# A change to a kernel

A Trainium2 kernel in raw Bass. Each change is traced through the code before it is run; then its result is given, and at the end why.

## The inputs

From the reference program:

~~~python
D_MODEL = 1024
BATCH = 1
SEQ = 1024
DEPTH = 2
CHUNK = 64
CONV_WIDTH = 512
CONV_GROUPS = 8
CONV_K = 3
RWKV_WIDTH = 512
RWKV_HEAD = 64
RWKV_HEADS = RWKV_WIDTH // RWKV_HEAD
D_DECAY_LORA = 64
D_AAA_LORA = 64
D_GATE_LORA = 128
A_COLS = 3 * CONV_WIDTH
RWKV_COLS = 3 * RWKV_WIDTH + D_DECAY_LORA + D_AAA_LORA + D_GATE_LORA
EVEN_IN_COLS = A_COLS + RWKV_COLS
EVEN_MIX_WIDTH = CONV_WIDTH + RWKV_WIDTH
N_HEADS = 16
N_KV_HEADS = 2
GROUP = N_HEADS // N_KV_HEADS
HEAD_DIM = 64
WINDOW = 128
WINDOW_CHUNKS = WINDOW // CHUNK
BAND = WINDOW_CHUNKS * CHUNK
QKV_COLS = (N_HEADS + 2 * N_KV_HEADS) * HEAD_DIM
D_FF = 4 * D_MODEL
EPS = 1e-6
LNX_EPS = 64e-5
NEG_INF = -1e30
N_EVEN = (DEPTH + 1) // 2
N_ODD = DEPTH // 2
kernel_name = "hybrid_conv_rwkv7_swa_sink_encoder"
_drawn_inputs = setup_inputs
def setup_inputs(seed: int = 0) -> dict:
    key = jax.random.key(seed)
    ks = jax.random.split(key, 32)
    nrm = lambda k, shape, scale: jax.random.normal(k, shape, jnp.float32) * scale
    d = D_MODEL
    return {
        "x": nrm(ks[0], (BATCH, SEQ, d), 1.0),
        "norm_mix": 1.0 + nrm(ks[1], (DEPTH, d), 0.02),
        "norm_mlp": 1.0 + nrm(ks[2], (DEPTH, d), 0.02),
        "mlp_up": nrm(ks[3], (DEPTH, d, D_FF), d ** -0.5),
        "mlp_down": nrm(ks[4], (DEPTH, D_FF, d), D_FF ** -0.5),
        "w_in_ab": nrm(ks[5], (N_EVEN, d, EVEN_IN_COLS), d ** -0.5),
        "conv_w": nrm(ks[6], (N_EVEN, CONV_K, CONV_WIDTH), CONV_K ** -0.5),
        "shift_mu": jax.random.uniform(ks[7], (N_EVEN, RWKV_COLS), jnp.float32),
        "w0": jax.random.uniform(ks[8], (N_EVEN, RWKV_WIDTH), jnp.float32, -3.0, 1.0),
        "w_decay2": nrm(ks[9], (N_EVEN, D_DECAY_LORA, RWKV_WIDTH), 0.5 * D_DECAY_LORA ** -0.5),
        "a0": nrm(ks[10], (N_EVEN, RWKV_WIDTH), 0.1),
        "w_aaa2": nrm(ks[11], (N_EVEN, D_AAA_LORA, RWKV_WIDTH), 0.5 * D_AAA_LORA ** -0.5),
        "w_gate2": nrm(ks[12], (N_EVEN, D_GATE_LORA, RWKV_WIDTH), D_GATE_LORA ** -0.5),
        "k_k": 0.85 + nrm(ks[13], (N_EVEN, RWKV_WIDTH), 0.05),
        "k_a": 1.0 + nrm(ks[14], (N_EVEN, RWKV_WIDTH), 0.05),
        "r_k": nrm(ks[15], (N_EVEN, RWKV_HEADS, RWKV_HEAD), 0.1),
        "lnx_w": 1.0 + nrm(ks[16], (N_EVEN, RWKV_WIDTH), 0.02),
        "lnx_b": nrm(ks[17], (N_EVEN, RWKV_WIDTH), 0.02),
        "w_out_ab": nrm(ks[18], (N_EVEN, EVEN_MIX_WIDTH, d), EVEN_MIX_WIDTH ** -0.5),
        "w_qkv": nrm(ks[19], (N_ODD, d, QKV_COLS), d ** -0.5),
        "q_gain": 1.0 + nrm(ks[20], (N_ODD, HEAD_DIM), 0.02),
        "k_gain": 1.0 + nrm(ks[21], (N_ODD, HEAD_DIM), 0.02),
        "sinks": nrm(ks[22], (N_ODD, N_HEADS), 0.5),
        "w_o": nrm(ks[23], (N_ODD, N_HEADS * HEAD_DIM, d), (N_HEADS * HEAD_DIM) ** -0.5),
    }
def setup_inputs(seed=0):
    import zlib
    import numpy as np
    out = dict(_drawn_inputs(seed))
    spreads = {}
    factors = {'w_decay2': 3.162,
     'a0': 3.376,
     'k_k': 8.0,
     'k_a': 3.184,
     'lnx_w': 8.0,
     'lnx_b': 8.0,
     'q_gain': 8.0,
     'k_gain': 8.0,
     'sinks': 4.662}
    for name, (base, spread) in spreads.items():
        noise = np.random.default_rng([zlib.crc32(name.encode()), seed]).standard_normal(out[name].shape)
        drawn = base * np.exp(spread * noise) if base else spread * noise
        out[name] = __import__('jax').numpy.asarray(drawn.astype(out[name].dtype))
    for name, factor in factors.items():
        out[name] = (out[name] * factor).astype(out[name].dtype)
    return out
~~~

## The kernel

This version passes the check below. Parts that the changes do not touch are left out, as marked.

~~~python
from contextlib import ExitStack
import numpy as np
import concourse.bass as bass
from concourse import mybir
from concourse.alu_op_type import AluOpType as ALU
ACT = mybir.ActivationFunctionType
AXX = mybir.AxisListType.X
F32 = mybir.dt.float32
F32R = mybir.dt.float32r
P = 128
D = 1024
S = 1024
KD = D // P
HALF = 512
NT = S // P
RH = 64
NP_ = 4
KAPPA = 0.6065306597126334
EPS = 1e-6
LNX_EPS = 64e-5
LEVELS = 6
MASKED = 4
NQ, NKV = 16, 2
WIN = 192
GF = 4
NG = 4096 // P // GF
C_ID, C_BLK, C_ONE, C_MU, C_MX, C_M0, C_RST, C_DIST = 0, 128, 256, 384, 640, 1408, 1536, 2048
C_I32 = C_M0 + 32
C_END = C_DIST + 2 * WIN
V_MIX, V_MLP, V_MU, V_W0, V_A0, V_KK, V_KA, V_RK, V_LW, V_LB, V_CW, V_QG, V_KG = (
    0, 16, 32, 46, 50, 54, 58, 62, 66, 70, 74, 86, 87)
V_ROWS = 88
V_QS = 88
STAGE = {"in": (0, 0), "out": (26, 26), "mlp0": (34, 34), "qkv": (98, 130), "wo": (108, 140),
         "mlp1": (116, 148)}
A_END = 148 + 96
N_EARLY = 15
N_LATE = 5
H_FILL = {"in": 0, "out": 1, "mlp0": 2, "qkv": 3, "wo": 4, "mlp1": 5}
# ... lines 40 to 59 left out
    seen = (key // RH == row // RH) | (key // RH == row // RH + 1)
# ... lines 61 to 64 left out
def hybrid_trunk(nc, x, norm_mix, norm_mlp, mlp_up, mlp_down, w_in_ab, conv_w, shift_mu, w0,
                 w_decay2, a0, w_aaa2, w_gate2, k_k, k_a, r_k, lnx_w, lnx_b, w_out_ab, w_qkv,
                 q_gain, k_gain, sinks, w_o, consts, out):
    ya_dram = nc.dram_tensor("ya_spill", (4, P, S), F32).ap()
    base = 16512
    def at(name, shape, kb, dt=F32):
        return nc.alloc_sbuf_tensor_at(name, [P] + shape, dt, offset=base + int(kb * 1024))
    X = at("residual", [KD, S], 0)
    Hh = at("h_hi", [KD, S], 32, F32R)
    Hl = at("h_lo", [KD, S], 64, F32R)
    WR = at("w_raw", [2, 1024], 96)
    WH = at("w_hi", [2, 1024], 104, F32R)
    WL = at("w_lo", [2, 1024], 112, F32R)
    ACh = at("mlp_hi", [GF, S], 120, F32R)
    ACl = at("mlp_lo", [GF, S], 136, F32R)
    RKV = at("rkv", [12, S], 120)
    WA = at("decay_aaa_in", [S], 168)
    GL = at("gate_in", [S], 172)
# ... lines 83 to 85 left out
    CON = at("constants", [C_END], 189)
    LOR = at("lora_w", [3, 4 * P], 197)
    VT = at("vectors", [96], 203)
    SNK = at("sink_cols", [NQ], 203.375)
    NSNK = at("minus_sinks", [NQ], 203.4375)
    T6 = at("prep_t6", [4, P], 203.5)
    GS = at("decay_ends", [2, 2, 4], 205.5)
    GSR = at("decay_ends_raw", [2, 4], 205.625)
    T7 = at("prep_t7", [4, P], 205.75)
    NR = at("key_norms", [2 * NP_], 188.84375)
    VR = at("group_norms", [2 * NP_], 188.875)
    RI = at("rms_inverse", [S], 203.5)
    SSQ = at("sum_squares", [NT], 188.625)
    RIV = at("rms_inverse_tokens", [2 * NT], 188.6875)
    XIN = at("x_in_tile", [4, KD, P], 120)
    VROW = at("vector_rows", [P], 136)
    T0, T1, T2, T3, T4, T5 = (at(f"prep_t{n}", [4, P], 32 + 2 * n) for n in range(6))
    TIC = at("diag_inv", [8, 32], 44)
    TTC = at("diag_inv_t", [8, 32], 45)
    YLC = at("diag_y", [8, 32], 46)
    MTC = at("diag_mt", [8, 32], 47)
    TOK = at("token_major", [3, 4 * P], 48)
    MTRB = at("mt_rb", [8, 2, P], 56)
    ARBK = at("a_r_b_k_dec", [2, 4, 4, P], 64)
    XLC = at("diag_x", [MASKED, 8, 32], 176)
    NTRK = at("nt_rk", [8, 2, P], 80)
    TIT = at("tri_inv_t", [8, P], 88)
    ZZ = at("z_part", [4 * P], 92)
    UU = at("u_part", [4 * P], 94)
    Y5 = at("half_y", [8, RH], 108)
    TI5 = at("half_inv", [8, RH], 110)
    SQO = at("head_squares", [4, P], 116)
    BON = at("bonus", [2, 4, P], 180)
    SP_ = at("state_in", [4, P], 186)
    GG = at("decay_to_next", [4], 188)
    Q = at("q_then_o", [KD, S], 120)
    K2 = at("k_zero_padded", [NKV, 2, S + RH], 152)
    VP = at("v_padded", [S + 2 * RH], 169.5)
    QR = at("head_roots", [2 * NT], 188.75)
    SQ = at("squares", [S], 198.5)
    QST = at("q_tile", [2, KD, P], 32)
    VST = at("v_window", [2, 2, P], 43)
    VTOK = at("v_token_major", [9, P], 190.5)
    PP = at("probs", [2, NQ, WIN], 50)
    PTA = at("probs_t_a", [NQ, P], 74)
    PTB = at("probs_t_b", [NQ, P], 82)
    STA = at("softmax_stats", [2, 6, NQ], 90)
    with ExitStack() as ctx:
        PS = ctx.enter_context(nc.psum_tensor("ps", [P, 8, HALF], F32))
        def sem(name):
            return ctx.enter_context(nc.semaphore(name))
# ... lines 137 to 149 left out
        def waited(engine, name):
            engine.sem_inc(seq[name], 1)
# ... lines 152 to 154 left out
        def vb(row, n=4, m=P):
            return VT[:, row:row + n].unsqueeze(2).to_broadcast([P, n, m])
        def over(ap, n):
            return ap.unsqueeze(1).to_broadcast([P, n, ap.shape[1]])
        def acc(a_slot, half=None):
            return (PS[:, 2 * a_slot:2 * a_slot + 2, :] if half is None
                    else PS[:, 2 * a_slot + half, :])
        def acc2(a_slot):
            return acc(a_slot).rearrange("p b n -> p (b n)")
# ... lines 164 to 169 left out
        def load_unit(sp, slot, u, src, k=8):
            sp.wait_ge(w_lo, u + 1)
            sp.dma_start(WR[:, slot].rearrange("p (k n) -> p k n", k=k), src).then_inc(w_load[slot], 16)
        def split_hi(act, slot, n, need):
            act.wait_ge(w_load[slot], 16 * n + 16)
            act.wait_ge(acc_done, need)
            nc.scalar.copy(WH[:, slot], WR[:, slot]).then_inc(w_hi, 1)
        def split_lo(dve, slot, u):
            dve.wait_ge(w_hi, u + 1)
            nc.vector.tensor_tensor(WL[:, slot], WR[:, slot], WH[:, slot].bitcast(F32),
                                    ALU.subtract).then_inc(w_lo, 1)
        def load_stage(sp, name, src, units):
            u0, _ = STAGE[name]
            with sp.Fori(0, units // 2) as i:
                for j in range(2):
                    load_unit(sp, j, u0 + 2 * i + j, src[:, :, bass.ds((2 * i + j) * P, P)])
        def load_mlp(sp, l):
            u0, _ = STAGE[f"mlp{l}"]
            with sp.Fori(0, NG) as g:
                for j in range(4):
                    load_unit(sp, j % 2, u0 + 8 * g + j, wup[l][:, :, bass.ds(g * 512 + j * P, P)])
                for d in range(4):
                    src = wdn[l][bass.ds(g, 1)].rearrange("a p k n -> p (a k) n")
                    load_unit(sp, d % 2, u0 + 8 * g + 4 + d, src[:, :, 256 * d:256 * d + 256], k=4)
# ... lines 194 to 211 left out
        def dense_pe(t, name, units):
            u0, a0_ = STAGE[name]
            fill = H_FILL[name]
            with t.Fori(0, units // 2) as i:
                for j in range(2):
                    product(t, j, j, a0_ // 2 + i, u0 + 2 * i + j, 8, P, 0, Hh, Hl,
                            ready=(h_lo, 8 * fill) if j == 0 else None)
        act_lo = sem("mlp_lo_done")
        out_tr, out_st, out_dma = sem("out_transposed"), sem("out_staged"), [sem("out_dma0"), sem("out_dma1")]
        def out_transposes(t, k):
            chunk_done(t, "end", k)
            t.wait_ge(out_st, k + 1)
            for tile in range(NT):
                m = nc.tensor.transpose(bank(4 + 2 * (k % 2) + tile // 4)[:, tile % 4],
                                        X[:, k, tile * P:tile * P + P], ident)
            m.then_inc(out_tr, 1)
# ... lines 228 to 249 left out
            def group(g, between, after=None):
                for j in range(4):
                    product(t, j % 2, j % 2, a0_ // 2 + 6 * g + j // 2, u0 + 8 * g + j, 8, P, 0,
                            Hh, Hl, ready=(h_lo, 8 * H_FILL[f"mlp{l}"]) if j == 0 else None,
                            between=between if j == 0 else None)
                first_pair(g, after)
                for m in range(2, 8):
                    product(t, m // 2 % 2, m % 2, a0_ // 2 + 6 * g + 2 + m // 2, u0 + 8 * g + 4 + m // 2,
                            GF, 256, P * (m % 2), ACh, ACl, new_unit=m % 2 == 0,
                            between={2: lambda m=m: after(t, m - 1)} if after else None)
# ... lines 260 to 269 left out
        NORMS = {"in": 0, "mlp0": 1, "qkv": 2, "mlp1": 3}
        def chunk_done(engine, name, k):
            a_next = STAGE[name][1] if name in STAGE else A_END
            engine.wait_ge(acc_free[k % 2], (a_next - 8 + k) // 2 + 2)
        def residual_done(engine, name):
            chunk_done(engine, name, KD - 1)
        def norm_pool(pool, name):
            base = 13 * (NORMS[name] - 1)
            TT = nc.gpsimd.tensor_tensor
            for k in range(KD - 1):
                chunk_done(pool, name, k)
                if k:
                    pool.wait_ge(sq_pool, base + 2 * k - 1)
                TT((ST1 if k else ST2)[:, 0:S], X[:, k], X[:, k], ALU.mult).then_inc(sq_pool, 1)
                if k:
                    pool.wait_ge(sq_pool, base + 2 * k)
                    TT(ST2[:, 0:S], ST2[:, 0:S], ST1[:, 0:S], ALU.add).then_inc(sq_pool, 1)
# ... lines 287 to 299 left out
        def rms_root(act, sums):
            nc.scalar.activation(RIV[:, 0:NT], sums, ACT.Sqrt, bias=VT[:, 90:91], scale=1.0 / D).then_inc(rms_done, 1)
        def rms_spread(act, n):
            act.wait_ge(rinv_tr, n + 1)
            nc.scalar.copy(RI[:, :], PS[:, 4:6, :].rearrange("p b n -> p (b n)")).then_inc(ri_done, 1)
        def rms_invert(dve, n):
            dve.wait_ge(rms_done, n + 1)
            nc.vector.reciprocal(RIV[:, 0:NT], RIV[:, 0:NT]).then_inc(rinv_done, 1)
# ... lines 308 to 322 left out
            def sums():
                t.wait_ge(ss_add, n)
                for tile in range(NT):
                    m = nc.tensor.matmul(PS[:, 4, tile:tile + 1], ST2[:, tile * P:tile * P + P], ones[:, 0:1],
                                         start=True, stop=True)
                m.then_inc(ss_tok, 1)
            def spread():
                t.wait_ge(rinv_done, n + 1)
                for tile in range(NT):
                    m = nc.tensor.transpose(bank(4 + tile // 4)[:, tile % 4],
                                            RIV[:, tile:tile + 1].to_broadcast([P, P]), ident)
                m.then_inc(rinv_tr, 1)
            return {5: spread} if name == "in" else {2: sums, 5: spread}
        def bank(n):
            return PS[:, n, :].rearrange("p (a m) -> p a m", m=P)
        def scale_out(dve, dst, slot):
            nc.vector.tensor_tensor(dst, acc2(slot), RI[:, :], ALU.mult).then_inc(acc_free[slot], 1)
        def h_lo_split(dve, f, k, src, pos=None):
            pos = k if pos is None else pos
            dve.wait_ge(h_hi, 8 * f + pos + 1)
            nc.vector.tensor_tensor(Hl[:, k], src, Hh[:, k].bitcast(F32), ALU.subtract).then_inc(h_lo, 1)
        relu_sq, act_hi = sem("relu_squared"), sem("mlp_hi_done")
        def mlp_act(act, l, g, last=False):
# ... lines 346 to 348 left out
            for j in range(8):
                if not (last and j == 7):
                    split_hi(act, (j + 1) % 2, u0 // 2 + 4 * g + (j + 1) // 2, need[j + 1])
                if j < 4:
                    act.wait_ge(acc_free[j % 2], a0_ // 2 + 6 * g + j // 2 + 2)
                    nc.scalar.activation(ST1[:, 0:S], ST0[:, 0:S], ACT.Square).then_inc(relu_sq, 1)
                    act.wait_ge(relu_sq, n + j + 1)
                    nc.scalar.copy(ACh[:, j], ST1[:, 0:S]).then_inc(act_hi, 1)
                if last and j == 5:
                    out_copy(act, 0)
                    out_copy(act, 1)
        def out_copy(act, k):
            j = k % 2
            act.wait_ge(out_tr, k + 1)
            act.wait_ge(out_dma[j], 16 * (k // 2) + 16)
            nc.scalar.copy(OT[:, j].rearrange("p t n -> p (t n)"),
                           PS[:, 4 + 2 * j:6 + 2 * j, :].rearrange("p b n -> p (b n)")).then_inc(out_st, 1)
# ... lines 366 to 383 left out
        def residual_act(act, name, units):
            u0, a0_ = STAGE[name]
            with act.Fori(0, units // 2) as i:
                for j in range(2):
                    split_hi(act, 1 - j, u0 // 2 + i + j, a0_ + 2 * i + j + 2)
        def residual_dve(dve, name, units):
            u0, a0_ = STAGE[name]
            with dve.Fori(0, units // 2) as i:
                for j in range(2):
                    split_lo(dve, 1 - j, u0 + 2 * i + j + 1)
                    dve.wait_ge(acc_done, a0_ + 2 * i + j + 3)
                    xk = X[:, bass.ds(2 * i + j, 1), :]
                    nc.vector.tensor_tensor(xk, xk, acc2(j).unsqueeze(1), ALU.add).then_inc(acc_free[j], 1)
# ... lines 397 to 400 left out
        def in_act(act):
            def splits(first, end):
                with act.Fori(first, end) as i:
                    for j in range(2):
                        split_hi(act, 1 - j, i + j, 2 * i + j + 2)
            splits(0, 7)
            act.wait_ge(shift_done, 2 + 2)
            nc.scalar.activation(WA[0:RH, :], WA[0:RH, :], ACT.Tanh).then_inc(lora_act, 1)
            nc.scalar.activation(GL[:, :], GL[:, :], ACT.Sigmoid).then_inc(lora_act, 1)
            splits(7, 12)
            split_hi(act, 1, 12, 26)
        def in_dve(dve):
# ... lines 413 to 448 left out
            def rkv_shift(i, j):
                shift(dve, 2 * i + (2 + j), 2 * i + j, j, i + 7, RKV[:, bass.ds(2 * i + j, 1), :])
# ... lines 451 to 455 left out
            for j in range(2):
                rkv_shift(5, j)
        def shift(dve, n, m, slot, half, dst):
            st = (ST0, ST1)[slot]
            dve.wait_ge(acc_done, 2 * half + (slot + 3))
            dve.wait_ge(shift_done, n + 1)
            scale_out(dve, st[:, 1:S + 1], slot)
            dve.wait_ge(acc_free[slot], half + 2)
            nc.vector.tensor_tensor(dst, st[:, 0:S].unsqueeze(1), st[:, 1:S + 1].unsqueeze(1), ALU.subtract)\
                .then_inc(shift_diff, 1)
            dve.wait_ge(shift_diff, n + 1)
            mu = VT[:, bass.ds(V_MU + m, 1)]
            nc.vector.scalar_tensor_tensor(dst, dst, mu, st[:, 1:S + 1].unsqueeze(1), ALU.mult, ALU.add)\
                .then_inc(shift_done, 1)
        class Track:
            def __init__(self, name, steps):
                self.sem, self.steps, self.next = sem(name), steps, 0
            def done(self, instruction, step):
                assert self.steps[self.next] == step, (self.steps[self.next], step)
                self.next = (self.next + 1) % len(self.steps)
                instruction.then_inc(self.sem, 1)
            def wait(self, engine, chunk, step):
                engine.wait_ge(self.sem, len(self.steps) * chunk + (self.steps.index(step) + 1))
        two = (0, 1)
        prep_pool = Track("prep_pool", ["rk", "rk2", "lb"])
        prep_pe = Track("prep_pe", ["zw", "za", "n2", "nt", "bon"])
        prep_act = Track("prep_act", ["sq", "sw", "a", "nrm", "spread", "e1x", "e1", "e2", "g"])
        prep_dve = Track("prep_dve", ["kkr", "zws", "zas", "scan", "mid", "max", "end", "rcp", "d", "dx", "ka", "k2", "kkn",
                                      "a_dec", "k_dec", "b0", "r_dec", "b_dec", "bon"])
        lev_pe = Track("levels_pe", ["diag", "y0", "dt0", "y1", "dt1", "y2", "dt2", "y3", "dt3"])
        lev_act = Track("levels_act", ["y0", "y1", "y2", "y3"])
        lev_dve = Track("levels_dve", ["mtc", "i", "x0", "tt", "ti", "i0", "tt0", "i1", "tt1", "i2", "tt2", "i3", "tt3"])
        lev_pool = Track("levels_pool", ["x"])
        inv_pe = Track("inverse_pe", ["p1_0", "p1_1", "p2_0", "p2_1", "tok1", "tok3", "y4", "tok2", "dtt4", "dt4", "z",
                                      "y5", "dtt5"])
        inv_act = Track("inverse_act", ["tok1", "tok3", "half", "y4", "full", "tok2", "z", "y5"])
        inv_dve = Track("inverse_dve", ["m0", "m1", "n0", "n1", "t4", "tt4_0", "tt4_1", "tt5"])
        st_pe = Track("state_pe", ["u", "o"])
        sums_pe = Track("state_sums_pe", ["s"])
        st_act = Track("state_act", ["o"])
        st_dve = Track("state_dve", ["u", "s1_0", "s1_1", "s2_0", "s2_1"])
        next_dve = Track("next_decay_dve", ["gg"])
        out_pe = Track("out_pe", ["mean", "var", "vt", "gate"])
        out_act = Track("out_act", ["sq", "sd", "spread"])
        out_dve = Track("out_dve", ["d", "rcp", "m1", "m4", "yb"])
        out_pool = Track("out_pool", ["m2"])
        state_zero, blocks_zero = sem("state_zero"), sem("inverse_blocks_zero")
        B_T, B_Y, B_M, B_Z, B_H, B_PREP, B_OUT = 0, 1, (2, 3), 4, 5, 6, 7
        A_, R_, B_, K_ = 0, 1, 2, 3
        TOK_SLOT = {"tok1": (0, B_M[0]), "tok2": (1, B_M[0]), "tok3": (2, B_M[1])}
        def at_start(tile, n):
            return isinstance(tile, int) and tile < n
        def part(c, first):
            return RKV[:, first:first + 4, c * P:c * P + P]
        def quarter(i):
            return slice(32 * i, 32 * i + 32)
        def half_rows(i):
            return slice(RH * i, RH * i + RH)
        def block_bank(n, w):
            return PS[:, n, :].rearrange("p (h m) -> p h m", m=w)
        def by_parity(ap):
            return ap.rearrange("p (j g) m -> p g j m", g=2)
        def diag_const(col, heads=8):
            return over(CON[:, col:col + 32], heads)
        def by_head(ap, cols):
            return (ap.rearrange("p a (g m) -> p (a g) m", m=RH), cols.unsqueeze(2).to_broadcast([P, 2 * NP_, RH]))
        def state_blocks(par):
            return SP_[half_rows(par), :, half_rows(par)]
        def body_pe(t, n):
            inv, state, prep = 0 <= n < NT, n > 0, n + 1 < NT
            c, e = n - 1, n + 1
            s = n % 2
            MM, TR = nc.tensor.matmul, nc.tensor.transpose
            def diag_products(bank_n, left, right):
                for h in range(8):
                    for q in range(4):
                        m = MM(block_bank(bank_n, 32)[quarter(q), h], left[quarter(q), h], right[quarter(q), h],
                               start=True, stop=True)
                return m
            def level_y(k):
                if k:
                    lev_dve.wait(t, n, f"i{k - 1}")
                    lev_pool.wait(t, n, "x")
                else:
                    lev_dve.wait(t, n, "ti")
                lev_pe.done(diag_products(B_Y, XLC[:, k], TIC), f"y{k}")
            def level_dt(k):
                lev_act.wait(t, n, f"y{k}")
                if k:
                    lev_dve.wait(t, n, f"tt{k - 1}")
                lev_pe.done(diag_products(B_T, TTC, YLC), f"dt{k}")
            def row_products(q, b):
                for j in two:
                    for par in two:
                        rows = half_rows(par)
                        m = MM(PS[:, B_M[par], 2 * P * j:2 * P * j + 2 * P].rearrange("p (a m) -> p a m", m=P),
                               ARBK[rows, s, (B_, K_)[q], 2 * b + j], ARBK[rows, s, A_:R_ + 1, 2 * b + j],
                               start=True, stop=True)
                inv_pe.done(m, f"p{q + 1}_{b}")
            def to_tokens(name):
                for p in range(4):
                    src = {"tok1": ARBK[:, s, B_, p], "tok2": ARBK[:, s, K_, p],
                           "tok3": RKV[:, 8 + p, n * P:n * P + P]}[name]
                    m = TR(bank(TOK_SLOT[name][1])[:, p], src, ident)
                inv_pe.done(m, name)
            top, low = half_rows(0), half_rows(1)
            if inv:
                prep_dve.wait(t, n, "b_dec")
                if state:
                    lev_dve.wait(t, c, "tt3")
                    lev_act.wait(t, c, "y3")
                for p in range(4):
# ... lines 568 to 573 left out
            if state:
                inv_act.wait(t, c, "z")
                inv_dve.wait(t, c, "tt5")
                for h in range(8):
# ... lines 578 to 665 left out
            if inv:
                lev_dve.wait(t, n, "i3")
                if prep:
                    prep_dve.wait(t, e, "zas")
                for b in two:
                    q0, q1 = quarter(2 * b), quarter(2 * b + 1)
                    for h in range(8):
                        m = MM(block_bank(B_H, 32)[q1, h], MTRB[q0, h, 0, q1], TIC[q0, h], start=True, stop=True)
                inv_pe.done(m, "y4")
                if state:
                    st_dve.wait(t, c, "s2_1")
                else:
                    t.wait_ge(state_zero, 1)
                for p in range(4):
                    MM(bank(B_Z)[:, p], ARBK[:, s, A_, p], SP_[:, p], start=(p == 0), stop=False, skip_group_check=True)
                inv_act.wait(t, n, "tok1")
                to_tokens("tok2")
                inv_act.wait(t, n, "y4")
                lev_dve.wait(t, n, "tt3")
                for b in two:
                    q0, q1 = quarter(2 * b), quarter(2 * b + 1)
                    for h in range(8):
                        m = MM(block_bank(B_H, 32)[q0, 8 + h], YLC[q1, h], TTC[q1, h], start=True, stop=True)
                inv_pe.done(m, "dtt4")
                q1 = quarter(1)
                for h in range(8):
                    m = MM(block_bank(B_H, 32)[q1, 8 + h], TTC[q1, h], YLC[q1, h], start=True, stop=True)
                inv_pe.done(m, "dt4")
            if prep:
                prep_dve.wait(t, e, "kkn")
                prep_pool.wait(t, e, "rk2")
                prep_pe.done(MM(bank(B_PREP), blk, T7[:, :], start=True, stop=True), "bon")
            if inv:
                inv_act.wait(t, n, "tok3")
                for h in range(8):
                    m = MM(PS[:, B_Z, RH * h:RH * h + RH], NTRK[:, h, 0], TOK[:, 2, RH * h:RH * h + RH],
                           start=False, stop=True, skip_group_check=True)
                inv_pe.done(m, "z")
                inv_act.wait(t, n, "half")
                inv_dve.wait(t, n, "tt4_1")
                for h in range(8):
                    m = MM(block_bank(B_H, RH)[low, h], MTRB[top, h, 0, low], TI5[top, h], start=True, stop=True)
                inv_pe.done(m, "y5")
            if state:
                out_dve.wait(t, c, "m1")
                for p in range(4):
                    m = MM(bank(B_OUT)[:, p], LOR[:, 2, p * P:(p + 1) * P], GL[:, c * P:c * P + P],
                           start=True, stop=True)
                out_pe.done(m, "gate")
            if inv:
                inv_act.wait(t, n, "y5")
                for h in range(8):
                    m = MM(block_bank(B_H, RH)[top, h], Y5[low, h], TIT[low, h, low], start=True, stop=True)
                inv_pe.done(m, "dtt5")
        def body_act(act, n):
            inv, state, prep = 0 <= n < NT, n > 0, n + 1 < NT
            c, e = n - 1, n + 1
            A = nc.scalar.activation
            def level_y(k):
                lev_pe.wait(act, n, f"y{k}")
                lev_act.done(nc.scalar.copy(YLC[:, :], block_bank(B_Y, 32)[:, 0:8]), f"y{k}")
            def tokens(name):
                slot, bank_n = TOK_SLOT[name]
                inv_pe.wait(act, n, name)
                inv_act.done(nc.scalar.copy(TOK[:, slot], PS[:, bank_n]), name)
            if prep:
                prep_dve.wait(act, e, "kkr")
                prep_act.done(A(T6[:, :], T5[:, :], ACT.Square), "sq")
            if state:
                st_pe.wait(act, c, "o")
                waited(act, "act")
                st_act.done(nc.scalar.copy(part(c, 4), bank(B_OUT)), "o")
            if prep:
                prep_dve.wait(act, e, "zws")
                prep_act.done(A(T0[:, :], T0[:, :], ACT.Sigmoid), "sw")
            if inv:
                level_y(0)
            if prep:
                prep_dve.wait(act, e, "zas")
                prep_act.done(A(T1[:, :], T1[:, :], ACT.Sigmoid), "a")
                prep_pe.wait(act, e, "n2")
                prep_act.done(A(NR[:, :], PS[:, B_PREP, 0:2 * NP_], ACT.Sqrt), "nrm")
            if state:
                out_dve.wait(act, c, "d")
                out_act.done(A(SQO[:, :], part(c, 4), ACT.Square), "sq")
# ... lines 751 to 753 left out
            if inv:
                level_y(1)
            if prep:
                prep_dve.wait(act, e, "rcp")
                dst, src = by_head(T6[:, :], NR[:, :])
                prep_act.done(nc.scalar.copy(dst, src), "spread")
            if inv:
                level_y(2)
            if state:
                out_pe.wait(act, c, "var")
                out_act.done(A(VR[:, :], PS[:, B_OUT, 0:2 * NP_], ACT.Sqrt, bias=VT[:, 91:92], scale=1.0 / RH), "sd")
            if n == NT:
                mixed_act(act, 2)
            if inv:
                tokens("tok1")
                level_y(3)
            if state:
                out_dve.wait(act, c, "rcp")
                dst, src = by_head(SQO[:, :], VR[:, :])
                out_act.done(nc.scalar.copy(dst, src), "spread")
            if n == NT:
                mixed_act(act, 3)
            if inv:
                tokens("tok3")
                lev_dve.wait(act, n, "i3")
                nc.scalar.copy(TI5[quarter(0), :, 0:32], TIC[quarter(0)])
                inv_act.done(nc.scalar.copy(TI5[quarter(1), :, 32:RH], TIC[quarter(1)]), "half")
                inv_pe.wait(act, n, "y4")
                inv_act.done(nc.scalar.copy(YLC[:, :], block_bank(B_H, 32)[:, 0:8]), "y4")
            if prep:
                prep_dve.wait(act, e, "dx")
                prep_act.done(A(T4[:, :], T4[:, :], ACT.Exp, scale=-KAPPA), "e1x")
                prep_act.done(A(T2[:, :], T3[:, :], ACT.Exp, scale=-KAPPA), "e1")
                prep_act.wait(act, e, "e1")
                prep_act.done(A(T3[:, :], T3[:, :], ACT.Exp, scale=KAPPA), "e2")
            if inv:
                lev_dve.wait(act, n, "tt3")
                if state:
                    st_pe.wait(act, c, "u")
                for q in range(4):
                    m = nc.scalar.copy(TIT[quarter(q), :, quarter(q)], TTC[quarter(q)])
                inv_act.done(m, "full")
                tokens("tok2")
            if prep:
                prep_dve.wait(act, e, "end")
                prep_act.done(A(GS[:, e % 2], GSR[:, :], ACT.Exp, scale=-KAPPA), "g")
            if inv:
                inv_pe.wait(act, n, "z")
                inv_act.done(nc.scalar.copy(ZZ[:, :], PS[:, B_Z]), "z")
                inv_pe.wait(act, n, "y5")
                inv_act.done(nc.scalar.copy(Y5[RH:P], block_bank(B_H, RH)[RH:P]), "y5")
        def body_dve(dve, n):
            inv, state, prep = 0 <= n < NT, n > 0, n + 1 < NT
            c, e = n - 1, n + 1
            V, L, W = prep_dve, lev_dve, inv_dve
            TT, STT = nc.vector.tensor_tensor, nc.vector.scalar_tensor_tensor
            q0, q1, q2, q3 = (quarter(i) for i in range(4))
            def masked_products(q, b, step):
                inv_pe.wait(dve, n, f"p{q + 1}_{b}")
                W.done(TT((MTRB, NTRK)[q][:, 4 * b:4 * b + 4].rearrange("p (j g) a m -> p g j (a m)", g=2),
                          PS[:, B_M[0]:B_M[0] + 2].rearrange("p g (j m) -> p g j m", j=2),
                          CON[:, C_MU:C_MU + 2 * P].unsqueeze(1).unsqueeze(1).to_broadcast([P, 2, 2, 2 * P]),
                          ALU.mult), step)
            def level_sum(k):
                lev_pe.wait(dve, n, f"dt{k}")
                L.wait(dve, n, f"tt{k - 1}" if k else "ti")
                L.done(TT(TIC[:, :], TIC[:, :], block_bank(B_T, 32)[:, 0:8], ALU.add), f"i{k}")
            def level_transpose(k):
                L.wait(dve, n, f"i{k}")
                L.done(nc.vector.transpose(TTC[:, :], TIC[:, :]), f"tt{k}")
            def state_step(op, other, waits, steps):
                for par in two:
                    waits(par)
                    st_dve.done(TT(state_blocks(par), other(par), state_blocks(par), op), steps + str(par))
            if prep:
                if n >= 0:
                    V.wait(dve, n, "bon")
                V.done(TT(T5[:, :], part(e, 4), vb(V_KK), ALU.mult), "kkr")
            if inv:
# ... lines 833 to 835 left out
                L.wait(dve, n, "mtc")
                L.done(TT(TTC[:, :], MTC[:, :], diag_const(C_M0), ALU.mult), "i")
                L.done(TT(XLC[:, 0], MTC[:, :], diag_const(C_MX), ALU.mult), "x0")
                L.wait(dve, n, "i")
                L.done(TT(TTC[:, :], TTC[:, :], diag_const(C_I32), ALU.add), "tt")
            if state:
                st_pe.wait(dve, c, "u")
                st_dve.done(nc.vector.tensor_copy(UU[:, :], PS[:, B_M[1]]), "u")
            if prep:
# ... lines 845 to 925 left out
            if inv:
                inv_pe.wait(dve, n, "dt4")
                W.done(nc.vector.tensor_copy(TI5[q1, :, 0:32], block_bank(B_H, 32)[q1, 8:16]), "t4")
                W.done(nc.vector.tensor_copy(TIT[q0, :, q1], block_bank(B_H, 32)[q0, 8:16]), "tt4_0")
                W.done(nc.vector.tensor_copy(TIT[q2, :, q3], block_bank(B_H, 32)[q2, 8:16]), "tt4_1")
            if prep:
                prep_act.wait(dve, e, "e1x")
                V.wait(dve, e, "kkn")
# ... lines 934 to 940 left out
                V.done(TT(ARBK[:, e % 2, B_], T5[:, :], T3[:, :], ALU.mult), "b_dec")
            if state:
                out_pool.wait(dve, c, "m2")
                prep_pool.wait(dve, c, "lb")
                out_dve.done(TT(part(c, 4), part(c, 4), BON[:, c % 2], ALU.add), "m4")
            if prep:
                prep_pe.wait(dve, e, "bon")
                if state:
                    out_dve.wait(dve, c, "m4")
                V.done(TT(BON[:, e % 2], bank(B_PREP), part(e, 8), ALU.mult), "bon")
            if inv:
                inv_pe.wait(dve, n, "dtt5")
                W.done(nc.vector.tensor_copy(TIT[0:RH, :, RH:P], block_bank(B_H, RH)[0:RH]), "tt5")
            if inv and prep:
                prep_act.wait(dve, e, "g")
                next_dve.done(TT(GG[:, :], GS[:, n % 2, 1], GS[:, e % 2, 0], ALU.mult), "gg")
            if state:
                out_pe.wait(dve, c, "gate")
                out_dve.wait(dve, c, "m4")
                out_dve.done(TT(part(c, 0), part(c, 4), bank(B_OUT), ALU.mult), "yb")
        def body_pool(pool, n):
            inv, state, prep = 0 <= n < NT, n > 0, n + 1 < NT
            c, e = n - 1, n + 1
            TT = nc.gpsimd.tensor_tensor
            if inv:
                prep_dve.wait(pool, n, "bon")
                prep_pool.done(TT(BON[:, n % 2], BON[:, n % 2], vb(V_LB), ALU.add), "lb")
                lev_dve.wait(pool, n, "mtc")
                lev_pool.done(TT(XLC[:, 1:MASKED], MTC[:, :].unsqueeze(1).to_broadcast([P, MASKED - 1, 8, 32]),
                                 CON[:, C_MX + 32:C_MX + 32 * MASKED].rearrange("p (k m) -> p k m", m=32).unsqueeze(2)
                                 .to_broadcast([P, MASKED - 1, 8, 32]), ALU.mult), "x")
            if prep:
                prep_dve.wait(pool, e, "k2")
                prep_pool.done(TT(T7[:, :], T0[:, :], part(e, 0), ALU.mult), "rk")
                prep_pool.wait(pool, e, "rk")
                prep_pool.done(TT(T7[:, :], T7[:, :], vb(V_RK), ALU.mult), "rk2")
            if state:
                out_dve.wait(pool, c, "m1")
                out_pool.done(TT(part(c, 4), part(c, 4), vb(V_LW), ALU.mult), "m2")
        ya_back = sem("ya_back")
        def mixed_source(k):
            return RKV[:, k + 8] if k < 4 else RKV[:, k - 4]
        def mixed_act(act, k):
            if k == 0:
                act.wait_ge(ya_back, 16)
            if k == 4:
                out_dve.wait(act, NT - 1, "yb")
            nc.scalar.copy(Hh[:, k], mixed_source(k)).then_inc(h_hi, 1)
            if k == 0:
                split_hi(act, 0, 13, 28)
        def mixed_dve(dve, k):
            h_lo_split(dve, 1, k, mixed_source(k))
            if k == 0:
                split_lo(dve, 0, 26)
        qk_sq, qk_ms, qk_sd, qk_rc, qk_ex, qk_tr, qk_norm = (
            sem("qk_squared"), sem("qk_mean_square"), sem("qk_root"), sem("qk_inverted"), sem("qk_expanded"),
            sem("qk_inverse_transposed"), sem("qk_normed"))
        k2_in, v_tr, v_tok = sem("k2_in"), sem("v_transposed"), sem("v_token_major")
        SQB = (SQ[:, 0:S], ST2[:, 0:S])
        STB = (ST0[:, 0:S], ST1[:, 0:S])
        def qkv_pe(t):
            u0, a0_ = STAGE["qkv"]
            def unit(j, slot, half, between, ready=None):
                product(t, slot, slot, a0_ // 2 + half, u0 + j, 8, P, 0, Hh, Hl, ready=ready, between=between)
            def mean_square(n, slot):
                t.wait_ge(qk_sq, n + 1)
                for tile in range(NT):
                    m = nc.tensor.matmul(PS[:, 4, 2 * tile:2 * tile + 2], SQB[slot][:, tile * P:tile * P + P],
                                         blk[:, 0:P:RH], start=True, stop=True)
                m.then_inc(qk_ms, 1)
            def spread(n, slot):
                t.wait_ge(qk_ex, n + 1)
                t.wait_ge(qk_norm, n + 2)
                for tile in range(NT):
                    m = nc.tensor.transpose(bank(6 + tile // 4)[:, tile % 4],
                                            SQB[slot][:, tile * P:tile * P + P], ident)
                m.then_inc(qk_tr, 1)
            def norm_steps(n, slot):
                return {3: lambda: mean_square(n, slot), 6: lambda: spread(n, slot)}
            def v_transposes():
                t.wait_ge(acc_free[1], a0_ // 2 + 2)
                t.wait_ge(pads_zero, 3)
                t.wait_ge(qk_norm, 3)
                for n in range(9):
                    m = nc.tensor.transpose(bank((6, 7, 5)[n // 4])[:, n % 4], VP[:, P * n:P * n + P], ident)
                m.then_inc(v_tr, 1)
# ... lines 1027 to 1036 left out
        def qkv_act(act):
            u0, a0_ = STAGE["qkv"]
            def inverse_root(n, slot):
                act.wait_ge(qk_norm, 3 if at_start(n, 2) and n == 1 else n + 1)
                nc.scalar.activation(SQB[slot], STB[slot], ACT.Square).then_inc(qk_sq, 1)
                act.wait_ge(qk_ms, n + 1)
                nc.scalar.activation(QR[:, :], PS[:, 4, 0:2 * NT], ACT.Sqrt, bias=VT[:, 90:91], scale=1.0 / RH)\
                    .then_inc(qk_sd, 1)
                act.wait_ge(qk_rc, n + 1)
                nc.scalar.copy(SQB[slot].rearrange("p (a m) -> p a m", m=RH), QR[:, :].unsqueeze(2).to_broadcast(
                    [P, 2 * NT, RH])).then_inc(qk_ex, 1)
            def step(j, slot, i, n):
                split_hi(act, slot, u0 // 2 + i + 1, a0_ + j + 3)
                if n is not None:
                    act.wait_ge(acc_free[slot], a0_ // 2 + i + 2)
                    inverse_root(n, slot)
# ... lines 1053 to 1061 left out
        def qkv_dve(dve):
            u0, a0_ = STAGE["qkv"]
            def stage(j, slot, n, dst):
                dve.wait_ge(acc_done, a0_ + j + 3)
                if n is not None:
                    dve.wait_ge(qk_norm, 3 if at_start(n, 2) and n == 1 else n + 1)
                scale_out(dve, dst, slot)
            def invert(n):
                dve.wait_ge(qk_sd, n + 1)
                nc.vector.reciprocal(QR[:, :], QR[:, :]).then_inc(qk_rc, 1)
                dve.wait_ge(qk_tr, n + 1)
            def norm(n, slot, dst):
                invert(n)
                nc.vector.scalar_tensor_tensor(dst, STB[slot], VT[:, V_QS:V_QS + 1], acc_banks67, ALU.mult,
                                               ALU.mult).then_inc(qk_norm, 1)
            def q(n):
                return Q[:, bass.ds(n, 1), :].rearrange("p a n -> p (a n)")
# ... lines 1079 to 1117 left out
        def score_banks(g):
            return PS[:, 2 * (g % 2):2 * (g % 2) + 2, 0:2 * WIN]
        def q_tile(pool, tile, s):
            if not at_start(tile, 2):
                sc_pe.wait(pool, tile - 2, "sc3")
                waited(pool, "pool")
            q_pool.done(nc.gpsimd.tensor_copy(QST[:, s], Q[:, :, bass.ds(tile * P, P)]), "q")
        def v_tile(pool, tile, s):
            if not at_start(tile, 2):
                pv_pe.wait(pool, tile - 2, "pv")
                waited(pool, "pool")
            v_pool.done(nc.gpsimd.tensor_copy(VST[:, s], VTOK[:, bass.ds(tile, 2), :]), "v")
        def score_products(t, tile, s, g):
            if g == 0:
                q_pool.wait(t, tile, "q")
            if g >= 2:
                sc_dve.wait(t, tile, f"b{g - 2}")
            elif not at_start(tile, 1):
                sc_dve.wait(t, tile - 1, f"b{g + 2}")
            for j in two:
                m = nc.tensor.matmul(score_banks(g)[:, j].rearrange("p (a m) -> p a m", a=2), QST[:, s, 2 * g + j],
                                     K2[:, g // 2, :, bass.ds(tile * P, WIN)], start=True, stop=True)
            sc_pe.done(m, f"sc{g}")
# ... lines 1141 to 1169 left out
        def round_pe(t, new, old, s):
            for g in range(4):
                if new is not None and g < 3:
                    score_products(t, new, s, g + 1)
                if g == 3 and new is not None and not (isinstance(new, int) and new == NT - 1):
                    score_products(t, new + 1, 1 - s, 0)
                if old is not None:
                    probs_transposes(t, old, 1 - s, g)
            if old is not None:
                value_products(t, old, 1 - s)
# ... lines 1180 to 1218 left out
        def rest_copy(dve, tile, g):
            pv_pe.wait(dve, tile, f"tb{g}")
            if g == 0 and not at_start(tile, 1):
                pv_pe.wait(dve, tile - 1, "pv")
            pv_dve.done(nc.vector.tensor_copy(PTB[0:RH, 4 * g:4 * g + 4], bank(5)[0:RH]), f"e{g}")
# ... lines 1224 to 1255 left out
        def attention(engine, one_round):
            one_round(engine, 0, None, 0)
            one_round(engine, 1, 0, 1)
            with engine.Fori(0, (NT - 4) // 2) as i:
                for j in two:
                    one_round(engine, 2 * i + (2 + j), 2 * i + (1 + j), j)
            one_round(engine, NT - 2, NT - 3, 0)
            one_round(engine, NT - 1, NT - 2, 1)
            one_round(engine, None, NT - 1, 0)
        def attn_split(eng, act):
            for k in range(KD):
                if act:
                    if k == 0:
                        pv_act.wait(eng, NT - 1, "o1")
                    nc.scalar.copy(Hh[:, k], Q[:, k]).then_inc(h_hi, 1)
                else:
                    h_lo_split(eng, 4, k, Q[:, k])
        OT = at("out_chunk", [2, NT, P], 32)
        GX = [b[:, 0:S].rearrange("p (k n) -> p k n", k=KD) for b in (ST1, ST2)]
        def x_banks(tile):
            return PS[:, 2 * (tile % 2):2 * (tile % 2) + 2, :].rearrange("p b (k n) -> p (b k) n", n=P)
        PARAMETER_ROWS = [(V_MIX, norm_mix.rearrange("l (k p) -> (l k) p", p=P)),
# ... lines 1278 to 1332 left out
        def _(pool):
            pool.sem_inc(gl_free, 1)
            nc.gpsimd.memset(VT[:, 90:91], EPS).then_inc(eps_set, 1)
            nc.gpsimd.memset(VT[:, 91:92], LNX_EPS).then_inc(eps_set, 1)
            nc.gpsimd.memset(LOR[:, 0:2], 0.0).then_inc(lora_zero, 1)
            xin = x[0].rearrange("(t p) (k n) -> t p k n", p=P, n=P)
            for tile in range(NT):
# ... lines 1340 to 1350 left out
            pool.wait_ge(shift_done, 2 + 14)
            nc.gpsimd.memset(SP_[:, :], 0.0).then_inc(state_zero, 1)
            nc.gpsimd.memset(TIT[:, :, :], 0.0).then_inc(blocks_zero, 1)
            nc.gpsimd.memset(TI5[0:RH], 0.0).then_inc(blocks_zero, 1)
            pool.wait_ge(blocks_zero, 2)
            for n in range(-1, NT):
                body_pool(pool, n)
            inv_pe.wait(pool, NT - 1, "tok3")
            pool.dma_start(RKV[:, 8:12], ya_dram.rearrange("g p n -> p g n")).then_inc(ya_back, 16)
            body_pool(pool, NT)
            norm_pool(pool, "mlp0")
            residual_done(pool, "mlp0")
            nc.gpsimd.memset(K2[:, :, :, :], 0.0).then_inc(pads_zero, 1)
            nc.gpsimd.memset(VP[:, 0:RH], 0.0).then_inc(pads_zero, 1)
            nc.gpsimd.memset(VP[:, RH + S:], 0.0).then_inc(pads_zero, 1)
            norm_pool(pool, "qkv")
            pool.wait_ge(qk_norm, 3)
# ... lines 1368 to 1372 left out
            q_pool.wait(pool, 0, "q")
            nc.gpsimd.memset(PTB[RH:P], 0.0).then_inc(ptb_zero, 1)
            pool.wait_ge(ptb_zero, 1)
            attention(pool, round_pool)
            norm_pool(pool, "mlp1")
        def x_high(act, tile):
            act.wait_ge(x_gain, tile + 1)
            nc.scalar.copy(Hh[:, :, tile * P:tile * P + P], GX[tile % 2]).then_inc(h_hi, 1)
        @block.scalar
        def _(act):
            for row, src in PARAMETER_ROWS[7:]:
                act.dma_start(VROW[row:row + src.shape[0], :], src).then_inc(const_in, 16)
            for half in two:
                act.dma_start(VROW[V_QG:V_QG + 1, RH * half:RH * half + RH], q_gain).then_inc(const_in, 16)
                act.dma_start(VROW[V_KG:V_KG + 1, RH * half:RH * half + RH], k_gain).then_inc(const_in, 16)
            for tile in range(NT):
                cols = slice(tile * P, tile * P + P)
                act.wait_ge(x_tr, tile + 3)
                nc.scalar.copy(X[:, :, cols], x_banks(tile)).then_inc(x_ev, 1)
                if tile == NT - 1:
                    x_high(act, tile)
# ... lines 1394 to 1511 left out
_INS = ["x", "norm_mix", "norm_mlp", "mlp_up", "mlp_down", "w_in_ab", "conv_w", "shift_mu", "w0", "w_decay2",
        "a0", "w_aaa2", "w_gate2", "k_k", "k_a", "r_k", "lnx_w", "lnx_b", "w_out_ab", "w_qkv", "q_gain",
        "k_gain", "sinks", "w_o"]
def kernel(**inputs):
# ... lines 1516 to 1519 left out
    for name in _INS + ["consts"]:
        a = shape_constants() if name == "consts" else np.ascontiguousarray(inputs[name])
        arrays[f"in_{name}"] = a
        args[name] = nc.dram_tensor(f"in_{name}", a.shape, mybir.dt.from_np(a.dtype), kind="ExternalInput").ap()
    args["out"] = nc.dram_tensor("out_0", (1, S, D), F32, kind="ExternalOutput").ap()
# ... lines 1525 to 1528 left out
~~~

## The check

Each version is built for the chip and then run in the instruction-level simulator with its race detector on. The run must end, and the outputs must be finite and agree with the reference within bounds. A version can fail by a data race, a semaphore race, a deadlock, NaN or inf, wrong values, a read of memory that it has not written, or a refusal by the build. The simulator fills memory that was never written with NaN and refuses most reads of bytes that still belong to an earlier tile. The race detector takes semaphore waits and drains, with what follows from them, as order. Queue order serves between TensorE's matmuls and transposes, except in the row-tile case below; on another engine it does not order a compute instruction's write after an earlier compute instruction's read, whatever the distance. It also counts as data races, when nothing orders them, two engines on one PSUM bank and 32-partition quadrant, reads included; two matmuls from different row tiles of one tiling mode into one bank and quadrant; and two Pool instructions in which different Q7 cores both read or both write the same 16 partitions, the cores being counted from each operand's start partition. A wait on an engine's compute instruction covers its earlier compute instructions. Most reads of SBUF or PSUM bytes last written under another tensor's name are refused, padding included.

## Change 1, to the kernel above

~~~diff
--- before.py
+++ after.py
@@ -488,7 +488,8 @@
         lev_pool = Track("levels_pool", ["x"])
         inv_pe = Track("inverse_pe", ["p1_0", "p1_1", "p2_0", "p2_1", "tok1", "tok3", "y4", "tok2", "dtt4", "dt4", "z",
                                       "y5", "dtt5"])
-        inv_act = Track("inverse_act", ["tok1", "tok3", "half", "y4", "full", "tok2", "z", "y5"])
+        inv_act = Track("inverse_act", ["tok1", "tok3", "half", "y4", "tok2", "z", "y5"])
+        inv_pool = Track("inverse_pool", ["full"])
         inv_dve = Track("inverse_dve", ["m0", "m1", "n0", "n1", "t4", "tt4_0", "tt4_1", "tt5"])
         st_pe = Track("state_pe", ["u", "o"])
         sums_pe = Track("state_sums_pe", ["s"])
@@ -714,6 +715,7 @@
                 out_pe.done(m, "gate")
             if inv:
                 inv_act.wait(t, n, "y5")
+                inv_pool.wait(t, n, "full")
                 for h in range(8):
                     m = MM(block_bank(B_H, RH)[top, h], Y5[low, h], TIT[low, h, low], start=True, stop=True)
                 inv_pe.done(m, "dtt5")
@@ -787,12 +789,6 @@
                 prep_act.wait(act, e, "e1")
                 prep_act.done(A(T3[:, :], T3[:, :], ACT.Exp, scale=KAPPA), "e2")
             if inv:
-                lev_dve.wait(act, n, "tt3")
-                if state:
-                    st_pe.wait(act, c, "u")
-                for q in range(4):
-                    m = nc.scalar.copy(TIT[quarter(q), :, quarter(q)], TTC[quarter(q)])
-                inv_act.done(m, "full")
                 tokens("tok2")
             if prep:
                 prep_dve.wait(act, e, "end")
@@ -974,6 +970,13 @@
                 prep_pool.done(TT(T7[:, :], T0[:, :], part(e, 0), ALU.mult), "rk")
                 prep_pool.wait(pool, e, "rk")
                 prep_pool.done(TT(T7[:, :], T7[:, :], vb(V_RK), ALU.mult), "rk2")
+            if inv:
+                lev_dve.wait(pool, n, "tt3")
+                if state:
+                    st_pe.wait(pool, c, "u")
+                for q in range(4):
+                    m = nc.gpsimd.tensor_copy(TIT[quarter(q), :, quarter(q)], TTC[quarter(q)])
+                inv_pool.done(m, "full")
             if state:
                 out_dve.wait(pool, c, "m1")
                 out_pool.done(TT(part(c, 4), part(c, 4), vb(V_LW), ALU.mult), "m2")
~~~

### Trace

1. The diff, hunk by hunk.
- Hunk 1: "full" leaves the `inv_act` Track (8 steps to 7); a new Track `inv_pool` with one step "full" and a new semaphore "inverse_pool".
- Hunk 2: TensorE waits `inv_pool` "full" of tile n before the "dtt5" matmuls, which read `Y5[low]` and `TIT[low, h, low]` and write bank B_H = 5.
- Hunk 3: ScalarE loses the waits on `lev_dve` "tt3" and `st_pe` "u", and the four copies `TTC[quarter(q)]` to `TIT[quarter(q), :, quarter(q)]`.
- Hunk 4: the same two waits and four copies go into `body_pool` as `nc.gpsimd.tensor_copy`, between "rk2" and "m2".

2. Semaphore counts. `Track.wait` computes `len(self.steps) * chunk + index + 1`, so all `inv_act` waits by name follow the new list: "tok2" of tile 0 is 5, of tile 3 is 26, "y5" of tile 7 is 56. ScalarE's printed `done` order is tok1, tok3, half, y4, tok2, z, y5, which satisfies the assert. `inv_pool` rises once for each n = 0..7 and TensorE waits for n + 1. An `inv_act.wait(..., "full")` would raise in `steps.index`; no printed line holds one, and lines 578 to 665 and 845 to 925 are left out.

3. Operand legality. `TIT` ([P, 8, 128], kb 88) and `TTC` ([P, 8, 32], kb 45) are fp32 SBUF tensors, so GpSimd touches no PSUM. Both operands have shape [32, 8, 32] and start at partition 0, 32, 64 or 96. No space is added. `TTC` was written under its own name by `nc.vector.transpose(TTC[:, :], TIC[:, :])`, and the Pool waits for "tt3" (13n + 13) before reading.

4. The four copies against one another. The check counts a race where different Q7 cores both read or both write the same 16 partitions, cores counted from each operand's start. Copy q uses cores 0 and 1 on partitions 32q..32q+31. Copy 0 covers 0..31, copy 1 covers 32..63, copy 2 64..95, copy 3 96..127: no 16-partition group is shared. Only the q = 3 copy increments, and the check states that a wait on an engine's compute instruction covers its earlier compute instructions.

5. The Pool neighbours. Every other printed `body_pool` instruction spans 128 partitions from partition 0, so partitions 32..47 belong to core 2 and 48..63 to core 3. Copy 1 starts at 32 and uses core 0 for 32..47 and core 1 for 48..63. The Trainium skill, "GPSIMD Engine Reference", warns that consecutive Pool instructions are no barrier between cores, each core moving on when its own share ends. The check's rule names partitions, not bytes or tensors. Question: is the instruction before the copies ordered before them?
- n = 0: the preceding instruction is `TT(T7[:, :], T7[:, :], vb(V_RK), ALU.mult)`, "rk2" of tile 1, which reads and writes all 128 partitions. The Pool itself waits on "rk", not on "rk2". At n = 0 `state` is false, so the only wait is `lev_dve` "tt3" of tile 0.
- "rk2" waits behind `prep_dve.wait(pool, e, "k2")`. "k2" follows "dx" in `prep_dve`, and the printed waiter on "rk2" is TensorE before "bon", placed after "dt4". "dt4" itself follows `lev_dve.wait(t, n, "tt3")`. So "tt3" of tile n completes without any dependence on "rk2" of tile n + 1 through that waiter.
- n = 3: the extra wait on "u" of tile 2 covers TensorE work from the start of body 3, that is "bon" of tile 3 and so "rk2" of tile 3, but not "rk2" of tile 4, issued just before the copies.
The pair "rk2" and copy 1 writes partitions 32..47 from cores 2 and 0 with no wait between them.

6. The instruction after the copies. n = 0: next comes "lb" of body 1, behind `prep_dve.wait(pool, 1, "bon")`. VectorE's "bon" waits TensorE's "bon", which stands before the new `inv_pool.wait` in TensorE's stream; "tt5" comes after "bon" on VectorE. Nothing there follows "full". n ≥ 1: "m2" waits only `out_dve` "m1" of tile n - 1, and TensorE's wait on "m1" stands before the wait on "full". "m2" reads and writes `part(c, 4)` on 128 partitions, unordered against copies 1 to 3. n = 7 has no "rk2" but still has "m2". The same cross-core pattern appears on every trip. The passing code's `memset(PTB[RH:P], 0.0)` is fenced by `q_pool.wait(pool, 0, "q")` and `pool.wait_ge(ptb_zero, 1)`, which agrees with the partition-wide reading, `PTB` being unrelated to the neighbours' tensors.

7. Readers of `TIT`. "dtt5" has the new wait. The "u" matmuls of tile c come after "dtt5" of c in TensorE's queue and so after that wait. Overwrite in the next trip: the Pool waits "u" of tile c (which covers "dtt5" of c too). The first zeroing is closed by `pool.wait_ge(blocks_zero, 2)` on the Pool. VectorE's "tt4_0", "tt4_1", "tt5" write off-diagonal blocks, disjoint bytes. One loss appears: `pool.wait_ge(blocks_zero, 2)` orders the Pool only, as before, so nothing changes for them.

8. Overwrite of `TTC` after the Pool's read. The next write is "i" of tile n + 1 on VectorE. VectorE ran "tt5" of tile n earlier behind `inv_pe.wait(dve, n, "dtt5")`, and "dtt5" follows the wait on "full". That chain closes it.

9. Waits removed from ScalarE. "tt3": ScalarE's earlier `inv_pe.wait(act, n, "y4")` and `lev_dve.wait(act, n, "i3")` stay; later writes are `TOK[:, 1]`, `GS`, `ZZ`, `Y5`. "u" of tile c guarded `ZZ`; ScalarE already waited `st_pe` "o" of c at the top of the body, which comes after "u" in the Track. "tok2" waits TensorE's "tok2", later in its stream than "u". Nothing is lost here.

10. Deadlock. The Pool now reaches "m2" only after "tt3" and "u". "tt3" needs Pool's "x", issued earlier in the body. VectorE waits for "m2" after "t4", which is later than "tt3". TensorE's wait on "full" needs the Pool past "rk2", which needs VectorE's "k2"; TensorE already waited on "rk2" before "bon". No cycle forms.

11. Weighing. Counts, legality, the `TIT` and `TTC` cross-engine orders and deadlock all close on printed lines. What stays open is the Pool-against-Pool pair of steps 5 and 6: copies starting at partitions 32, 64 and 96 sit directly beside full-width instructions with no wait on either side, first at n = 0 with "rk2" of tile 1. Under the check's stated rule this is present on every schedule. The doubt is whether the detector also demands overlapping bytes; the rule's wording and the fence around the `PTB` memset point against that. The forecast is a data race between Pool instructions on different Q7 cores.

Verdict before the run: it fails with a data race (chance of passing: 17 in 100).

### Result

The version failed with a data race.

~~~text
RaceCondition: Serialization hazard (Pool instruction with Q7 core 2 reading SBUF partitions 32-47 then Pool instruction with Q7 core 0 reading SBUF partitions 32-47): the earlier instruction is Pool instruction #29 and engine Pool is only synchronized with Pool instructions through #28 when the current instruction issues; two Q7 cores both reading, or both writing, the same 16 SBUF partitions at the same time can corrupt data and hang the Pool engine (seen on trn2 hardware). Make the Pool engine wait for the earlier instruction's completion before it issues the current one.
Earlier instruction:
I-546 :  PL TensorTensor wait:S[prep_pool]>=4 out=[dt.float32@prep_t7_71_set:[[512, 128], [1, 512]]] in=[dt.float32@prep_t7_71_set:[[512, 128], [1, 512]], dt.float32@vectors_65_set+62:[[96, 128], [1, 4], [0, 128]]] op=AluOpType.mult  update:S[prep_pool]++1
Current instruction:
I-549 :  PL TensorCopy out=[dt.float32@tri_inv_t_94_set+32800:[[1024, 32], [128, 8], [1, 32]]] in=[dt.float32@diag_inv_t_86_set+8192:[[256, 32], [1, 256]]] 
~~~

## Trying a fix

Steps 5 and 6 found this. `prep_pool>=4` names "rk2" of tile 1 (#29); `tri_inv_t+32800`, 32 · 1024 + 32, names copy 1. Cores 2 and 0 meet on partitions 32-47. Pool completion waits are needed before the copies and after "full", before "m2" or "lb".

~~~diff
--- before.py
+++ after.py
@@ -975,7 +975,10 @@
                 if state:
                     st_pe.wait(pool, c, "u")
+                if prep:
+                    prep_pool.wait(pool, e, "rk2")
                 for q in range(4):
                     m = nc.gpsimd.tensor_copy(TIT[quarter(q), :, quarter(q)], TTC[quarter(q)])
                 inv_pool.done(m, "full")
+                inv_pool.wait(pool, n, "full")
             if state:
                 out_dve.wait(pool, c, "m1")
~~~

The first wait counts 3e + 2, already issued by the Pool, and covers its earlier compute instructions. At n = 7, "tt3" follows "x" through TensorE's level products. The second wait, n + 1, holds back "m2" or the next "lb". Both wait on issued Pool work, so no cycle arises; no step or space is added. The main risk is a hidden dependence on ScalarE's old "full" in left-out lines, which steps 7 to 9 make unlikely. Chance of passing: 90 in 100.

The patched version passed the check.

The run confirms that the two Pool waits pass the check, and that n = 7 needs no first wait of its own; the patched version was not run on a chip. The patch cures the fault and keeps the copies on the Pool. It gives up the overlap of Q7 cores across those instructions. The second wait, which no run tested alone, could instead stand directly before "m2" and, for n = 0, before "lb".

## Why change 1 failed

The rule comes from the check, and the message reports the same hazard: different Q7 cores may not both read, or both write, the same 16 partitions unordered, cores counted from the operand's start. Before the change "rk2" had only full-width Pool neighbours, and the copies ran on ScalarE. On trn2 such a meeting has been seen to corrupt data and hang the engine; whether these instructions meet depends on timing, and this version was not run on a chip.

The trace in hindsight. Step 5 decided it. It named the writes; the message reports the reads of the same pair. Step 7's "One loss appears" is false: `pool.wait_ge(blocks_zero, 2)` is unchanged and no order is lost. The counts 5, 26, 56 and 13n + 13 hold. Step 11's doubt is settled: the two instructions share no tensor, so overlapping bytes are not required. Step 2 (no remaining wait on "full"), step 7 ("u" reading `TIT`) and step 9 ("u" guarding `ZZ`) rested on left-out lines. Step 6's fault was not reported; the patched version closes it as well.

To carry over. When an instruction is moved onto the Pool queue, count its Q7 cores from each operand's start partition and compare them with those of the Pool instructions before and after it. Where different cores both read, or both write, the same 16 partitions, the later instruction must issue only after a wait that covers the completion of the earlier one, or after an explicit drain of the Pool, even where the tensors differ. Waits carried over from the old engine follow the data dependencies and may leave such a pair unordered.
